# A change to a kernel

A Trainium2 kernel in raw Bass. Each change is traced through the code before it is run; then its result is given, and at the end why.

## The inputs

From the reference program:

~~~python
D_MODEL = 1024
BATCH = 1
SEQ = 512
DEPTH = 1
CTX_LEN = 256
GRID_W = 64
EPS = 1e-6
DN_HEADS = 8
DN_DK = 128
DN_DV = 128
DN_QK = DN_HEADS * DN_DK
DN_V = DN_HEADS * DN_DV
DN_CONV = 3
DN_CHUNK = 64
ATTN_HEADS = 8
ATTN_KV_HEADS = 2
ATTN_GROUP = ATTN_HEADS // ATTN_KV_HEADS
ATTN_DH = 128
ATTN_Q = ATTN_HEADS * ATTN_DH
ATTN_KV = ATTN_KV_HEADS * ATTN_DH
Q_BLOCK = 128
ROPE_THETA = 10000.0
ROPE_FREQS = ATTN_DH // 4
FFN_HIDDEN = 2816
FFN_RES_WEIGHT = 0.5
N_MOD = 9
IN_SIZES = (2 * DN_QK + DN_V, DN_V, 4 * DN_HEADS, ATTN_Q, 2 * ATTN_KV, 2 * D_MODEL)
IN_W = 2 * DN_QK + DN_V + DN_V + 4 * DN_HEADS + ATTN_Q + 2 * ATTN_KV + 2 * D_MODEL
kernel_name = 'hybrid_deltanet_gqa_macaron_prefix_block'
_drawn_inputs = setup_inputs
def setup_inputs(seed: int = 0) -> dict:
    key = jax.random.key(seed)
    ks = jax.random.split(key, 28)
    f32 = jnp.float32
    def nrm(i, shape, std):
        return std * jax.random.normal(ks[i], shape, f32)
    def gain(i, shape):
        return 1.0 + 0.1 * jax.random.normal(ks[i], shape, f32)
    dt = jnp.exp(jax.random.uniform(ks[15], (DEPTH, 2, DN_HEADS), f32, math.log(1e-3), math.log(1e-1)))
    return {
        'x': nrm(0, (BATCH, SEQ, D_MODEL), 1.0),
        'c': nrm(1, (BATCH, D_MODEL), 1.0),
        'ctx': nrm(2, (BATCH, CTX_LEN, D_MODEL), 1.0),
        'c_ctx': nrm(3, (D_MODEL,), 1.0),
        'w_mod': nrm(4, (DEPTH, D_MODEL, N_MOD * D_MODEL), 0.5 * D_MODEL ** -0.5),
        'b_mod': nrm(5, (DEPTH, N_MOD * D_MODEL), 0.01),
        'ffn1_pre': gain(6, (DEPTH, D_MODEL)),
        'ffn1_post': gain(7, (DEPTH, D_MODEL)),
        'ffn1_w_gu': nrm(8, (DEPTH, D_MODEL, 2 * FFN_HIDDEN), D_MODEL ** -0.5),
        'ffn1_w_down': nrm(9, (DEPTH, FFN_HIDDEN, D_MODEL), FFN_HIDDEN ** -0.5),
        'mix_pre': gain(10, (DEPTH, D_MODEL)),
        'mix_post': gain(11, (DEPTH, D_MODEL)),
        'w_in': nrm(12, (DEPTH, D_MODEL, IN_W), D_MODEL ** -0.5),
        'dn_conv': nrm(13, (DEPTH, DN_CONV, 2 * DN_QK + DN_V), DN_CONV ** -0.5),
        'dn_a_log': jnp.log(jax.random.uniform(ks[14], (DEPTH, 2, DN_HEADS), f32, 1.0, 16.0)),
        'dn_dt_bias': dt + jnp.log(-jnp.expm1(-dt)),
        'dn_out_norm': gain(16, (DEPTH, DN_DV)),
        'w_dn_out': nrm(17, (DEPTH, DN_V, D_MODEL), DN_V ** -0.5),
        'attn_q_norm': gain(18, (DEPTH, ATTN_DH)),
        'attn_k_norm': gain(19, (DEPTH, ATTN_DH)),
        'w_attn_out': nrm(20, (DEPTH, ATTN_Q, D_MODEL), ATTN_Q ** -0.5),
        'w_out': nrm(21, (DEPTH, D_MODEL, D_MODEL), D_MODEL ** -0.5),
        'ffn2_pre': gain(22, (DEPTH, D_MODEL)),
        'ffn2_post': gain(23, (DEPTH, D_MODEL)),
        'ffn2_w_gu': nrm(24, (DEPTH, D_MODEL, 2 * FFN_HIDDEN), D_MODEL ** -0.5),
        'ffn2_w_down': nrm(25, (DEPTH, FFN_HIDDEN, D_MODEL), FFN_HIDDEN ** -0.5),
    }
def setup_inputs(seed=0):
    import zlib
    import numpy as np
    out = dict(_drawn_inputs(seed))
    spreads = {}
    factors = {'b_mod': 3.823,
     'ffn1_post': 3.426,
     'attn_q_norm': 8.0,
     'attn_k_norm': 8.0,
     'ffn2_pre': 2.87,
     'ffn2_post': 3.91,
     'dn_out_norm': 3.493}
    for name, (base, spread) in spreads.items():
        noise = np.random.default_rng([zlib.crc32(name.encode()), seed]).standard_normal(out[name].shape)
        drawn = base * np.exp(spread * noise) if base else spread * noise
        out[name] = jnp.asarray(drawn.astype(out[name].dtype))
    for name, factor in factors.items():
        out[name] = (out[name] * factor).astype(out[name].dtype)
    return out
~~~

## The kernel

This version passes the check below. Parts that the changes do not touch are left out, as marked.

~~~python
import numpy as np
import concourse.bass as bass
from concourse import mybir
from concourse.alu_op_type import AluOpType as ALU
from contextlib import ExitStack
ACT = mybir.ActivationFunctionType
AX = mybir.AxisListType
F32 = mybir.dt.float32
F32R = mybir.dt.float32r
P = 128
D = 1024
KT = D // P
CTX, SEQ = 256, 512
T = CTX + SEQ
NC_CTX, NC_X = CTX // P, SEQ // P
NCH = NC_CTX + NC_X
EPS = 1e-6
H = 8
HKV = 2
DH = 128
HID = 2816 // P
FCH = [8, 8, 6]
RING = 4
N_FFN = 2 * HID + 3 * KT
B_FFN1 = 0
B_KV = B_FFN1 + N_FFN
B_Q = B_KV + 5
B_DN = B_Q + H
B_MERGE = B_DN + 4 * H
B_OUT = B_MERGE + 4 * KT
B_FFN2 = B_OUT + KT
NBLK = B_FFN2 + N_FFN
N_MOD = 72
N_MOD0 = 16
DVE_MOD0 = [8, 9, 10, 11, 12, 13]
LEVELS = 7
V_PRE1, V_POST1, V_PREM, V_POSTM, V_PRE2, V_POST2 = range(0, 48, 8)
V_BMOD = 48
V_QN, V_KN, V_DN, V_ALOG, V_DT = range(V_BMOD + N_MOD, V_BMOD + N_MOD + 5)
V_C = V_DT + 1
NV = V_C + 2 * KT
G_CONV, G_BETA, G_GC, G_BEG, G_KD, G_DCY = 0, 9, 21, 33, 45, 57
NG = 69
class Blk:
    def __init__(self, base, it, j):
        at = base + j
        self.n = at + it * 4
        self.raw = at % RING
        self.pair = at % 2
        self.turn = at // 2 + it * 2
        self.load = at // RING + it
        self.base, self.it, self.j = base, it, j
    def ahead(self, d):
        return Blk(self.base, self.it, self.j + d)
def build(nc, W, WMOD, XT, VEC, CONV, CA, CB, OUT, XS, stop=None, dbg=None):
    ctx = ExitStack()
    with ctx:
        base0 = 16512
        def at(name, kb, shape, dt=F32):
            return nc.alloc_sbuf_tensor_at(name, [P] + shape, dt, offset=base0 + int(kb * 1024))
        def sem(name):
            return ctx.enter_context(nc.semaphore(name))
# ... lines 63 to 65 left out
        h_hi = at("h_hi", 32, [KT, T], F32R)
        h_lo = at("h_lo", 56, [KT, T], F32R)
# ... lines 68 to 76 left out
        ident, ones, tri_ge, tri_le, swap = (ca[:, i, :] for i in range(5))
# ... lines 78 to 80 left out
        X = at("X", 100, [KT, T])
        g_hi = at("g_hi", 124, [8, T], F32R)
        g_lo = at("g_lo", 148, [8, T], F32R)
        Y = at("Y", 172, [KT, T])
# ... lines 85 to 109 left out
        q_raw, q_sq, q_rs, q_n = ([b0[:, 0:SEQ], at(f"q_{n}1", 171 + 2 * i, [SEQ])[:]]
                                  for i, (n, b0) in enumerate((("raw", a_raw), ("sq", a_sq), ("rs", a_rs), ("n", a_n))))
# ... lines 112 to 147 left out
        ps = ctx.enter_context(nc.psum_tensor("ps", [P, 8, 512], F32))
        S = {}
        def s(name):
            if name not in S:
                S[name] = sem(name)
            return S[name]
# ... lines 154 to 156 left out
        SQ = {0: 0, 2: 1, 3: 2, 4: 3}
        segs_all = [(0, CTX, 0), (CTX, T, 1)]
        segs_x = [(CTX, T, 1)]
        def bank(blk, seg):
            b = 2 * blk.pair + seg
            return ps[:, b, 0:(CTX, SEQ)[seg]]
        def half(x, lv, odd):
            n = 1 << lv
            return x.rearrange("p c (b e n) -> p c b e n", e=2, n=n)[:, :, :, odd, :]
        def halves(x, lv):
            return x.rearrange("p (c b n) -> p c b n", c=3, n=1 << lv)
        def loop(eng, iters, body, peel=False):
            if iters - peel > 0:
                with eng.Fori(0, iters - peel, 1) as it:
                    body(it)
            if peel:
                body(iters - 1)
        def all_read(eng, blocks):
            for p_ in range(2):
                eng.wait_ge(psum_read[p_], (blocks + 1 - p_) // 2 + 1)
        def ffn_parts(b0):
            b, hid = b0, 0
            for c, n in enumerate(FCH):
                yield "up", b, 2 * n, c, hid
                b += 2 * n
                yield "down", b, KT, c, hid
                b += KT
                hid += n
# ... lines 185 to 202 left out
            def load(n, slot):
                sp.wait_ge(s("w_split"), n - RING + 1)
                sp.dma_start(raw[:, slot], Wv[bass.ds(n, 1)].rearrange("b p k n -> p (b k) n"))\
                  .then_inc(w_loaded[slot], 16)
# ... lines 207 to 222 left out
        def _(g):
# ... lines 224 to 233 left out
            with g.Fori(0, (N_MOD - N_MOD0) // 2 - 1, 1) as it:
                for u in range(2):
                    g.wait_ge(s("mod_part"), it * 2 + (u + 2))
                    g.dma_start(w_mod[:, u], Mv[bass.ds(it * 2 + (N_MOD0 + 2 + u), 1)].rearrange("b p k n -> p (b k) n"))\
                     .then_inc(wmod_loaded[u], 16)
            g.wait_ge(s("mod_part"), N_MOD - N_MOD0 + 1)
            g.wait_ge(s("ss_ready"), 2)
            g.dma_start(cb[:], CB).then_inc(s("cb_loaded"), 16)
            if stop == "ffn1":
                return
            g.wait_ge(s("h_ready"), 2 * KT)
            g.dma_start(XS, X[:, :, CTX:T]).then_inc(s("x_spilled"), 16)
            g.wait_ge(s("x_spilled"), 16)
            def q_copies(it):
                g.wait_ge(s("o_at"), it * 4 + 1)
                for j in range(4):
                    g.wait_ge(s("at_rot"), it * 4 + (j + 3))
                    if j >= 2:
                        g.wait_ge(s("at_s"), it * 16 + 4 * (j - 1))
                    g.tensor_copy(a_q[:, j % 2, :], o_at[:, bass.ds(it * 4 + j, 1), :].rearrange("p a n -> p (a n)"))\
                     .then_inc(s("at_qc"), 1)
# ... lines 255 to 260 left out
            def bc(x):
                return x.unsqueeze(2).to_broadcast([P, x.shape[1], P])
# ... lines 263 to 265 left out
                def level(lv):
                    g.tensor_tensor(d_s[lv % 2][:, 1], d_l[:, 1], masks[:, 1, lv, :].unsqueeze(1).to_broadcast([P, NCH, P]),
                                    ALU.mult).then_inc(s("lvl1"), 1)
# ... lines 269 to 306 left out
        def _(a):
            zero, one, eps, eps_q = (small[:, i:i + 1] for i in range(4))
            def split(b):
                a.wait_ge(w_loaded[b.raw], (b.load + 1) * 16)
                a.activation(w_hi[:, b.pair], raw[:, b.raw], ACT.Copy).then_inc(s("w_hi"), 1)
            def step(b):
                a.wait_ge(s("gemm_done"), b.n + 1)
                if not (isinstance(b.n, int) and b.n + 2 >= NBLK):
                    split(b.ahead(2))
            def read_out(b, dst, seg_list, func=ACT.Copy):
                for lo, hi, sg_ in seg_list:
                    last = a.activation(dst(lo, hi), bank(b, sg_), func)
                last.then_inc(psum_read[b.pair], 1)
            def squares(r, src, lo, ready=None):
                q = SQ[r]
                for k in range(KT):
                    if q or k >= 2:
                        a.wait_ge(s("sq_used"), KT * q + k - 1)
                    if ready is not None:
                        a.wait_ge(s("x_new"), ready + k + 1)
                    a.activation(n_sq[:, k % 2, lo:T], src(k), ACT.Square).then_inc(s("sq_ready"), 1)
            def rstd(r, lo):
                if r in (2, 4):
                    a.wait_ge(s("sq_used"), KT * (SQ[r] + 1))
                else:
                    a.wait_ge(s("ss_ready"), (r + 1) // 2 + 1)
                segs = segs_all if lo == 0 else segs_x
                for l, h_, sg_ in segs:
                    last = a.activation(n_rs[:, l:h_], ps[:, 4 + sg_, 0:h_ - l], ACT.Ln, bias=eps, scale=1.0 / D)
                last.then_inc(s("ln_ready"), 1)
                a.wait_ge(s("ln_ready"), r + 1)
                a.activation(n_rs[:, lo:T], n_rs[:, lo:T], ACT.Exp, scale=-0.5).then_inc(s("rstd"), 1)
            def pre_norm(r, p, lo):
# ... lines 340 to 343 left out
                for k in range(KT):
                    a.wait_ge(s("nrm_ready"), KT * p + k + 1)
                    if k >= 2:
                        a.wait_ge(s("h_ready"), KT * p + k - 1)
                    for l, h_, sg_ in (segs_all if lo == 0 else segs_x):
                        last = a.activation(n_t2[:, k % 2, l:h_], n_t[:, k % 2, l:h_], ACT.Identity,
                                            bias=mod[:, 8 * mi + k, sg_:sg_ + 1], scale=drv[:, 2 * p, k, sg_:sg_ + 1])
                    last.then_inc(s("h_full"), 1)
                    a.wait_ge(s("h_full"), KT * p + k + 1)
                    a.activation(h_hi[:, k, lo:T], n_t2[:, k % 2, lo:T], ACT.Copy).then_inc(s("h_rounded"), 1)
            def ffn(i, b0, seg_list, peel_last):
                lo = seg_list[0][0]
                for kind, b, n, c, hid in ffn_parts(b0):
                    lastpart = peel_last and kind == "down" and c == 2
                    def up(it):
                        for j in range(4):
                            blk = Blk(b, it, j)
                            step(blk)
                            if j % 2 == 0:
                                read_out(blk, lambda l, h_: sg[:, l:h_], seg_list, ACT.Silu)
                            else:
                                a.wait_ge(psum_read[blk.pair], blk.turn + 2)
                                p_ = it * 2 + j // 2
                                a.activation(g_hi[:, bass.ds(p_, 1), lo:T].rearrange("p a n -> p (a n)"), gt[:, lo:T],
                                             ACT.Copy).then_inc(s("g_rounded"), 1)
                    def down(it):
                        for j in range(4):
                            blk = Blk(b, it, j)
                            step(blk)
                            if c == 0:
                                read_out(blk, lambda l, h_: Y[:, bass.ds(it * 4 + j, 1), l:h_].rearrange("p a n -> p (a n)"),
                                         seg_list)
                            if c == len(FCH) - 1:
                                a.wait_ge(psum_read[blk.pair], blk.turn + 2)
                                a.wait_ge(s("ysq_used"), it * 4 + (9 * i + j + 1))
                                a.activation((sg, gt)[j % 2][:, lo:T], Y[:, bass.ds(it * 4 + j, 1), lo:T].rearrange("p a n -> p (a n)"),
                                             ACT.Square).then_inc(s("ysq"), 1)
                    loop(a, n // 4, up if kind == "up" else down, lastpart)
# ... lines 382 to 395 left out
            def item_norm(n, width):
                a.activation(a_sq[:, 0:width], a_raw[:, 0:width], ACT.Square).then_inc(s("at_sq"), 1)
                a.wait_ge(s("at_ss"), n + 1)
                if width == T:
                    a.activation(a_rs[:, 0:CTX], ps[:, 4, 0:CTX], ACT.Ln, bias=eps, scale=1.0 / DH)
                    a.activation(a_rs[:, CTX:T], ps[:, 5, 0:SEQ], ACT.Ln, bias=eps, scale=1.0 / DH).then_inc(s("at_ln"), 1)
                else:
                    a.activation(a_rs[:, 0:SEQ], ps[:, 4, 0:SEQ], ACT.Ln, bias=eps, scale=1.0 / DH).then_inc(s("at_ln"), 1)
                a.wait_ge(s("at_ln"), n + 1)
                a.activation(a_rs[:, 0:width], a_rs[:, 0:width], ACT.Exp, scale=-0.5).then_inc(s("at_rs"), 1)
            for j in range(2):
                blk = Blk(B_KV, 0, j)
                step(blk)
                if j:
                    a.wait_ge(s("at_nrm"), j)
                read_out(blk, lambda l, h_: a_raw[:, l:h_], segs_all)
                a.wait_ge(psum_read[blk.pair], blk.turn + 2)
                item_norm(j, T)
            for j in range(2, 4):
                blk = Blk(B_KV, 0, j)
                step(blk)
                a.wait_ge(s("at_nrm"), 2)
                if j == 3:
                    a.wait_ge(s("at_vt"), 1)
# ... lines 420 to 433 left out
            a.wait_ge(s("ba_gc"), 1)
            a.activation(bgt[:, 1, :], bgt[:, 0, :], ACT.Exp).then_inc(s("ba_x"), 1)
            a.wait_ge(s("ba_gt"), 1)
            for d in range(2):
                a.activation(gall[:, :, G_DCY + 6 * d:G_DCY + 6 * d + 6],
                             ps[:, 6, 96:192].rearrange("p (c e h) -> p e h c", c=NCH, e=2)[:, d], ACT.Exp)\
                 .then_inc(s("ba_x"), 1)
            a.activation(bgt[:, 2, :], bgt[:, 2, :], ACT.Exp).then_inc(s("ba_x"), 1)
            a.wait_ge(s("x_spilled"), 16)
            def q_rstd(n, sl):
                a.wait_ge(s("at_ss"), n + 3)
                a.activation(q_rs[sl], ps[:, 4 + sl, 0:SEQ], ACT.Ln, bias=eps, scale=1.0 / DH).then_inc(s("at_ln"), 1)
                a.wait_ge(s("at_ln"), n + 3)
                a.activation(q_rs[sl], q_rs[sl], ACT.Exp, scale=-0.5).then_inc(s("at_rs"), 1)
            def queries(it):
                for j in range(4):
                    n = it * 4 + j
                    blk = Blk(B_Q, it, j)
                    step(blk)
                    a.wait_ge(s("at_nrm"), n + 1)
                    a.activation(q_raw[j % 2], bank(blk, 1), ACT.Copy).then_inc(psum_read[blk.pair], 1)
                    a.wait_ge(psum_read[blk.pair], blk.turn + 2)
                    a.activation(q_sq[j % 2], q_raw[j % 2], ACT.Square).then_inc(s("at_sq"), 1)
                    if j:
                        q_rstd(it * 4 + (j - 1), (j - 1) % 2)
                q_rstd(it * 4 + 3, 1)
            loop(a, 2, queries)
            a.wait_ge(s("gall"), 1)
            a.wait_ge(s("at_rot"), H + 2)
            def heads(it):
                a.wait_ge(s("o_at"), it * 4 + 1)
                a.activation(a_vc[:], a_v[:, :, bass.ds(it, 1), :].rearrange("p c a n -> p (c a) n"),
                             ACT.Copy).then_inc(s("at_vcur"), 1)
                def evac_pt(i):
                    a.wait_ge(s("at_tr"), it * 16 + (i + 1))
                    t = i % 4
                    a.activation(a_pt[i // 4 % 2][:, :, P * t:P * t + P].rearrange("p (b c) n -> p b c n", b=2),
                                 ps[:, 0:2, 0:384].rearrange("p b (c n) -> p b c n", c=3), ACT.Copy)\
                     .then_inc(s("at_pt"), 1)
                def out_head(j):
                    n = it * 4 + j
                    a.wait_ge(s("at_pv"), n + 1)
                    a.activation(o_at[:, bass.ds(n, 1), :].rearrange("p a n -> p (a n)"), ps[:, 2 + j % 2, 0:SEQ], ACT.Copy)\
                     .then_inc(s("o_at"), 1)
                for i in range(16):
                    t = i % 4
                    a.wait_ge(s("at_max"), it * 16 + (i + 1))
                    a.activation(a_p[:, i % 2, :].rearrange("p (b n) -> p b n", b=2),
                                 ps[:, 4 + 2 * (i % 2):6 + 2 * (i % 2), 0:384],
                                 ACT.Exp, bias=a_m[:, 1, t:t + 1], scale=DH ** -0.5,
                                 accum_out=a_m[:, 2, t:t + 1]).then_inc(s("at_p"), 1)
                    if i:
                        evac_pt(i - 1)
                    if i >= 4 and t == 2:
                        out_head(i // 4 - 1)
                evac_pt(15)
                out_head(3)
# ... lines 491 to 493 left out
            def take(b):
                a.wait_ge(s("gemm_done"), b.n + 1)
                if b.j:
                    a.wait_ge(s("conv"), b.it * 3 + b.j)
                    a.activation(d_up[:, 1:CTX + 1], bank(b, 0), ACT.Copy)
                a.activation(d_up[:, CTX + 3:T + 3], bank(b, 1), ACT.Copy).then_inc(psum_read[b.pair], 1)
                split(b.ahead(2))
# ... lines 501 to 567 left out
            def merge(it):
                for j in range(4):
                    blk = Blk(B_MERGE, it, j)
                    step(blk)
                    dst = (m_a[:], m_s[:, 0, :], m_b[:], m_s[:, 1, :])[j]
                    if j < 2:
                        a.wait_ge(s("merged"), it + 1)
                    if j == 2:
                        a.wait_ge(s("gated"), it * 2 + 1)
                    read_out(blk, lambda l, h_: dst, segs_x, ACT.Sigmoid if j % 2 else ACT.Copy)
                a.wait_ge(s("merged"), it + 2)
                a.activation(m_hi[:, bass.ds(it, 1), :].rearrange("p a n -> p (a n)"), m_b[:], ACT.Copy).then_inc(s("m_rounded"), 1)
            loop(a, KT, merge)
            def out_proj(it):
                for j in range(4):
                    blk = Blk(B_OUT, it, j)
                    step(blk)
                    read_out(blk, lambda l, h_: Y[:, bass.ds(it * 4 + j, 1), l:h_].rearrange("p a n -> p (a n)"), segs_x)
# ... lines 586 to 595 left out
        def _(v):
            def split(b):
                v.wait_ge(s("w_hi"), b.n + 1)
                v.tensor_tensor(w_lo[:, b.pair], raw[:, b.raw], w_hi[:, b.pair].bitcast(F32), ALU.subtract)\
                 .then_inc(s("w_split"), 1)
            def step(b):
                if not (isinstance(b.n, int) and b.n + 2 >= NBLK):
                    split(b.ahead(2))
            def mod_part(done, load, slot):
                v.wait_ge(wmod_loaded[slot], (load + 1) * 16)
                v.wait_ge(s("mod_fold"), done + 1)
                for k in range(KT):
                    for c in range(2):
                        acc = m_part[:, slot, c, :]
                        if k == 0:
                            x = v.tensor_scalar(acc, w_mod[:, slot, k, :], silc[:, k, c:c + 1], None, ALU.mult)
                        else:
                            v.wait_ge(s("mod_acc"), done * 14 + (2 * k + c - 1))
                            x = v.scalar_tensor_tensor(acc, w_mod[:, slot, k, :], silc[:, k, c:c + 1], acc, ALU.mult, ALU.add)
                        if k < KT - 1:
                            x.then_inc(s("mod_acc"), 1)
                x.then_inc(s("mod_part"), 1)
            def mod_sums(u0, u1, bank_):
                bias = vec[:, V_BMOD + u0:V_BMOD + u1].unsqueeze(2).to_broadcast([P, u1 - u0, 2])
                v.tensor_tensor(mod[:, u0:u1, :], ps[:, bank_, 2 * u0:2 * u1].rearrange("p (u c) -> p u c", c=2), bias, ALU.add)\
                 .then_inc(s("mod_out"), 1)
            def derive(i, mi, vcol, add, mul):
                gain = vec[:, vcol:vcol + KT].unsqueeze(2).to_broadcast([P, KT, 2])
                return v.scalar_tensor_tensor(drv[:, i], mod[:, 8 * mi:8 * mi + 8, :], add if add else mul, gain,
                                              ALU.add if add else ALU.mult, ALU.mult)
            def sum_squares(r, lo):
                r = SQ[r]
                for k in range(KT):
                    v.wait_ge(s("sq_ready"), KT * r + k + 1)
                    if k == 0:
                        if r:
                            v.wait_ge(s("sq_used"), KT * r)
                        v.tensor_copy(n_acc[:, lo:T], n_sq[:, 0, lo:T]).then_inc(s("sq_used"), 1)
                    else:
                        v.wait_ge(s("sq_used"), KT * r + k)
                        v.tensor_tensor(n_acc[:, lo:T], n_acc[:, lo:T], n_sq[:, k % 2, lo:T], ALU.add).then_inc(s("sq_used"), 1)
            def pre_norm(r, p, lo):
                v.wait_ge(s("rstd"), r + 1)
                def low(k):
                    v.wait_ge(s("h_rounded"), KT * p + k + 1)
                    v.tensor_tensor(h_lo[:, k, lo:T], n_t2[:, k % 2, lo:T], h_hi[:, k, lo:T].bitcast(F32), ALU.subtract)\
                     .then_inc(s("h_ready"), 1)
                for k in range(KT):
                    if k >= 2:
# ... lines 645 to 649 left out
            def post_norm(r, p, lo):
                v.wait_ge(s("rstd"), r + 1)
                v.wait_ge(s("h_ready"), KT * (p + 1))
                for k in range(KT):
                    if k >= 2:
                        v.wait_ge(s("x_new"), KT * p + k - 1)
                    v.tensor_tensor(n_t[:, k % 2, lo:T], Y[:, k, lo:T], n_rs[:, lo:T], ALU.mult).then_inc(s("yn"), 1)
                    v.wait_ge(s("yn"), KT * p + k + 1)
                    for l, h_, sg_ in (segs_all if lo == 0 else segs_x):
                        last = v.scalar_tensor_tensor(X[:, k, l:h_], n_t[:, k % 2, l:h_], drv[:, 2 * p + 1, k, sg_:sg_ + 1],
                                                      X[:, k, l:h_], ALU.mult, ALU.add)
                    last.then_inc(s("x_new"), 1)
                v.wait_ge(s("x_new"), KT * (p + 1))
            def ffn(i, b0, seg_list, peel_last, mod_from=None):
                lo = seg_list[0][0]
                u0 = mod_from
                pairs = i * HID
                ys = 2 * KT * i
                for kind, b, n, c, hid in ffn_parts(b0):
                    lastpart = peel_last and kind == "down" and c == 2
                    def up(it, b=b, hid=hid, u0=u0):
                        for j in range(4):
                            blk = Blk(b, it, j)
                            if j % 2 == 0:
                                step(blk)
                            else:
                                v.wait_ge(s("gemm_done"), blk.n + 1)
                                v.wait_ge(psum_read[1 - blk.pair], blk.ahead(-1).turn + 2)
                                v.wait_ge(s("g_ready"), it * 2 + (pairs + hid + j // 2 + 1))
                                for l, h_, sg_ in seg_list:
                                    last = v.tensor_tensor(gt[:, l:h_], sg[:, l:h_], bank(blk, sg_), ALU.mult)
                                last.then_inc(psum_read[blk.pair], 1)
                                step(blk)
                                p_ = it * 2 + j // 2
                                v.wait_ge(s("g_rounded"), it * 2 + (pairs + hid + j // 2 + 1))
                                v.tensor_tensor(g_lo[:, bass.ds(p_, 1), lo:T].rearrange("p a n -> p (a n)"), gt[:, lo:T],
                                                g_hi[:, bass.ds(p_, 1), lo:T].rearrange("p a n -> p (a n)").bitcast(F32),
                                                ALU.subtract).then_inc(s("g_ready"), 1)
                            if u0 is not None:
                                mod_part(it * 4 + (u0 + j), it * 2 + (u0 // 2 + j // 2), j % 2)
                    def down(it, b=b, c=c, u0=u0):
                        for j in range(4):
                            blk = Blk(b, it, j)
                            step(blk)
                            if c:
                                v.wait_ge(s("gemm_done"), blk.n + 1)
                                yk = Y[:, bass.ds(it * 4 + j, 1), :].rearrange("p a n -> p (a n)")
                                for l, h_, sg_ in seg_list:
                                    last = v.tensor_tensor(yk[:, l:h_], yk[:, l:h_], bank(blk, sg_), ALU.add)
                                last.then_inc(psum_read[blk.pair], 1)
                            if u0 is not None and j % 2:
                                mod_part(it * 2 + (u0 + j // 2), it + u0 // 2, j // 2)
                            if c == len(FCH) - 1:
                                v.wait_ge(s("ysq"), it * 4 + (KT * i + j + 1))
                                v.wait_ge(s("ysq_used"), it * 4 + (9 * i + j + 2))
                                v.tensor_tensor(y_acc[:, lo:T], y_acc[:, lo:T], (sg, gt)[j % 2][:, lo:T], ALU.add)\
                                 .then_inc(s("ysq_used"), 1)
                    if kind == "down" and c == len(FCH) - 1:
                        v.memset(y_acc[:], 0.0).then_inc(s("ysq_used"), 1)
                    if kind == "down" and c:
                        all_read(v, b - 2 * FCH[c])
                    loop(v, n // 4, up if kind == "up" else down, lastpart)
                    if u0 is not None:
                        u0 += n if kind == "up" else n // 2
                all_read(v, b0 + N_FFN)
            zero, one, eps, eps_q = (small[:, i:i + 1] for i in range(4))
            v.memset(zero, 0.0)
            v.memset(one, 1.0)
            v.memset(eps, EPS)
            v.memset(eps_q, EPS * DH).then_inc(s("small_set"), 1)
            v.memset(m_part[:, 1], 0.0).then_inc(s("mod_part"), 1)
            sum_squares(0, 0)
            v.wait_ge(s("silc"), 1)
            for i, u in enumerate(DVE_MOD0):
                v.wait_ge(s(f"mod0_loaded{u // 4}"), 16)
                for k in range(KT):
                    for c in range(2):
                        acc, w = m0_part[:, i, c, :], w_mod0[u // 4][:, u % 4, P * k:P * k + P]
                        if k == 0:
                            x = v.tensor_scalar(acc, w, silc[:, k, c:c + 1], None, ALU.mult)
                        else:
                            v.wait_ge(s("mod0_acc"), 14 * i + 2 * k + c - 1)
                            x = v.scalar_tensor_tensor(acc, w, silc[:, k, c:c + 1], acc, ALU.mult, ALU.add)
                        if k < KT - 1:
                            x.then_inc(s("mod0_acc"), 1)
                x.then_inc(s("mod0_part"), 1)
            v.wait_ge(s("tables_loaded"), 16)
            v.wait_ge(s("mod_mm"), N_MOD0)
            mod_sums(0, N_MOD0, 7)
            v.wait_ge(s("mod_out"), 1)
            derive(0, 1, V_PRE1, 1.0, None).then_inc(s("drv"), 1)
            split(Blk(0, 0, 0))
            split(Blk(0, 0, 1))
            v.wait_ge(s("drv"), 1)
            pre_norm(0, 0, 0)
            ffn(0, B_FFN1, segs_all, False, 0)
            v.wait_ge(s("mod_fold"), N_MOD - N_MOD0 + 2)
            mod_sums(N_MOD0, N_MOD, 6)
# ... lines 748 to 758 left out
            def item(n, width, gain, dst_x, dst_c=None, bufs=(a_raw, a_rs, a_n), bk=6):
                v.wait_ge(s("at_rs"), n + 1)
                if dst_c is not None:
                    v.scalar_tensor_tensor(dst_c, bufs[0][:, 0:CTX], gain, bufs[1][:, 0:CTX], ALU.mult, ALU.mult)
                o = width - SEQ
                v.scalar_tensor_tensor(bufs[2][:, 0:SEQ], bufs[0][:, o:width], gain, bufs[1][:, o:width], ALU.mult, ALU.mult)\
                 .then_inc(s("at_nrm"), 1)
                v.wait_ge(s("at_nrm"), n + 1)
                if not (isinstance(n, int) and n == 0):
                    v.wait_ge(s("at_rot"), n)
                v.tensor_tensor(a_t1[:], bufs[2][:, 0:SEQ], rope_c, ALU.mult)
                v.wait_ge(s("at_swap"), n + 1)
                v.tensor_tensor(a_t2[:], ps[:, bk, :], rope_s, ALU.mult).then_inc(s("at_t2"), 1)
                v.wait_ge(s("at_t2"), n + 1)
                v.tensor_tensor(dst_x, a_t1[:], a_t2[:], ALU.add).then_inc(s("at_rot"), 1)
            v.wait_ge(s("cb_loaded"), 16)
            for j in range(2):
# ... lines 776 to 800 left out
            def hc_of(t, d):
                return t[:, 48 * d:48 * d + 48].rearrange("p (c h) -> p h c", c=NCH)
# ... lines 803 to 811 left out
            last.then_inc(s("ba_gt"), 1)
            v.wait_ge(s("ba_x"), 1)
            v.wait_ge(s("ba_gc"), 2)
            for d in range(2):
                last = v.tensor_tensor(gall[:, :, G_BEG + 6 * d:G_BEG + 6 * d + 6],
                                       gall[:, :, G_BETA + 6 * d:G_BETA + 6 * d + 6], hc_of(bgt[:, 1], d), ALU.mult)
            v.wait_ge(s("ba_x"), 4)
            for d in range(2):
                last = v.tensor_copy(gall[:, :, G_KD + 6 * d:G_KD + 6 * d + 6], hc_of(bgt[:, 2], d))
            last.then_inc(s("gall"), 1)
            v.wait_ge(s("x_spilled"), 16)
            def queries(it):
                def query(j):
                    n = it * 4 + j
                    item(n + 2, SEQ, vec[:, V_QN:V_QN + 1], o_at[:, bass.ds(n, 1), :].rearrange("p a n -> p (a n)"),
                         bufs=(q_raw[j % 2], q_rs[j % 2], q_n[j % 2]), bk=6 + j % 2)
                for j in range(4):
                    step(Blk(B_Q, it, j))
                    if j:
                        query(j - 1)
                query(3)
            loop(v, 2, queries)
            def heads(it):
                def normalise(i):
                    t = i % 4
                    v.wait_ge(s("at_p"), it * 16 + (i + 1))
                    v.reciprocal(a_m[:, 2, t:t + 1], a_m[:, 2, t:t + 1]).then_inc(s("at_rc"), 1)
                    v.wait_ge(s("at_rc"), it * 16 + (i + 1))
                    v.tensor_scalar(a_p[:, i % 2, :], a_p[:, i % 2, :], a_m[:, 2, t:t + 1], None, ALU.mult)\
                     .then_inc(s("at_pn"), 1)
                for i in range(16):
                    t = i % 4
                    v.wait_ge(s("at_s"), it * 16 + (i + 1))
                    v.tensor_reduce(out=a_m[:, 0, t:t + 1], in_=ps[:, 4 + 2 * (i % 2):6 + 2 * (i % 2), 0:384],
                                    op=ALU.max, axis=AX.XY).then_inc(s("at_mx"), 1)
                    v.wait_ge(s("at_mx"), it * 16 + (i + 1))
                    v.tensor_scalar(a_m[:, 1, t:t + 1], a_m[:, 0, t:t + 1], -DH ** -0.5, None, ALU.mult)\
                     .then_inc(s("at_max"), 1)
                    if i:
                        normalise(i - 1)
                normalise(15)
# ... lines 853 to 855 left out
            def bc(x):
                return x.unsqueeze(2).to_broadcast([P, x.shape[1], P])
            v.wait_ge(s("gall"), 1)
            v.wait_ge(s("d_up0"), 1)
            def tables(h):
                v.tensor_copy(hc[:], gall[:, bass.ds(h, 1), :].rearrange("p a n -> p (a n)")).then_inc(s("hc"), 1)
            def dn_head(h, final):
                b = [Blk(B_DN, h, j) for j in range(4)]
                def conv(j):
                    v.wait_ge(psum_read[b[j].pair], b[j].turn + 2)
                    lo = CTX + 2 if j == 0 else 0
                    n = T + 2 - lo
                    c = d_c[:, j, lo:]
                    tap = [hc[:, 3 * j + i:3 * j + i + 1] for i in range(3)]
                    v.tensor_scalar(c, d_up[:, lo:lo + n], tap[0], None, ALU.mult).then_inc(s("tap"), 1)
                    v.wait_ge(s("tap"), h * 6 + 2 * j + 1)
                    v.scalar_tensor_tensor(c, d_up[:, lo + 1:lo + 1 + n], tap[1], c, ALU.mult, ALU.add).then_inc(s("tap"), 1)
                    v.wait_ge(s("tap"), h * 6 + 2 * j + 2)
                    v.scalar_tensor_tensor(c, d_up[:, lo + 2:lo + 2 + n], tap[2], c, ALU.mult, ALU.add).then_inc(s("conv"), 1)
                    step(b[j])
# ... lines 876 to 895 left out
                def level(lv):
                    v.tensor_tensor(d_s[lv % 2][:, 0], d_l[:, 0], masks[:, 0, lv, :].unsqueeze(1).to_broadcast([P, NCH, P]),
                                    ALU.mult).then_inc(s("lvl0"), 1)
# ... lines 899 to 997 left out
            def out_proj(it):
                for j in range(4):
                    step(Blk(B_OUT, it, j))
# ... lines 1001 to 1008 left out
        def _(pe):
            def mm(out, lhsT, rhs, start=True, stop=True):
                return pe.matmul(out, lhsT, rhs, start=start, stop=stop)
            def gemm(b, hi, lo, seg_list, kt=KT, off=0, ready=None):
                pe.wait_ge(s("w_split"), b.n + 1)
                pe.wait_ge(psum_read[b.pair], b.turn + 1)
                for k in range(kt):
                    if ready is not None:
                        pe.wait_ge(ready[0], ready[1] + k + 1)
                    for i, (w, x) in enumerate(((w_hi, hi), (w_hi, lo), (w_lo, hi))):
                        for l, h_, sg_ in seg_list:
                            last = mm(bank(b, sg_), w[:, b.pair, k, :], x[:, k, l - off:h_ - off],
                                      k == 0 and i == 0, k == kt - 1 and i == 2)
                last.then_inc(s("gemm_done"), 1)
            def mod_fold(done, slot):
                pe.wait_ge(s("mod_part"), done + 1)
                for c in range(2):
                    col = 2 * (N_MOD0 - 1) + c
                    at_ = slice(2 * done + col, 2 * done + col + 1) if isinstance(done, int) else bass.ds(done * 2 + col, 1)
                    last = mm(ps[:, 6, at_], m_part[:, slot, c, :], ones[:, 0:1])
                last.then_inc(s("mod_fold"), 1)
            def sum_squares(r, lo):
                r = SQ[r]
                for k in range(KT):
                    pe.wait_ge(s("sq_ready"), KT * r + k + 1)
                    for l, h_, sg_ in (segs_all if lo == 0 else segs_x):
                        last = mm(ps[:, 4 + sg_, 0:h_ - l], ones, n_sq[:, k % 2, l:h_], k == 0, k == KT - 1)
                    last.then_inc(s("sq_used"), 1)
            def sum_partitions(r, lo):
                if r in SQ:
                    acc = n_acc
                    pe.wait_ge(s("sq_used"), KT * (SQ[r] + 1))
                else:
                    acc = y_acc
                    pe.wait_ge(s("ysq_used"), 10 if r == 1 else 19)
                for l, h_, sg_ in (segs_all if lo == 0 else segs_x):
                    last = mm(ps[:, 4 + sg_, 0:h_ - l], ones, acc[:, l:h_])
                last.then_inc(s("ss_ready"), 1)
            def ffn(i, b0, seg_list, mod_from=None):
                u0 = mod_from
                pairs = i * HID
                for kind, b, n, c, hid in ffn_parts(b0):
                    if kind == "up":
                        def body(it, b=b, u0=u0, c=c):
                            for j in range(4):
                                gemm(Blk(b, it, j), h_hi, h_lo, seg_list, ready=(s("h_ready"), 2 * KT * i) if j == 0 and c == 0 else None)
                                if u0 is not None:
                                    mod_fold(it * 4 + (u0 + j), 1 - j % 2)
                    else:
                        def body(it, b=b, u0=u0, c=c, hid=hid):
                            for j in range(4):
                                gemm(Blk(b, it, j), g_hi, g_lo, seg_list, FCH[c],
                                     ready=(s("g_ready"), pairs + hid + 1) if j == 0 else None)
                                if u0 is not None and j % 2:
                                    mod_fold(it * 2 + (u0 + j // 2), 1 - j // 2)
                    loop(pe, n // 4, body)
                    if u0 is not None:
                        u0 += n if kind == "up" else n // 2
            pe.wait_ge(s("silc"), 1)
            for u in range(N_MOD0):
                if u in DVE_MOD0:
                    continue
                pe.wait_ge(s(f"mod0_loaded{u // 4}"), 16)
                for k in range(KT):
                    last = mm(ps[:, 7, 2 * u:2 * u + 2], w_mod0[u // 4][:, u % 4, P * k:P * k + P], silc[:, k, :],
                              k == 0, k == KT - 1)
                last.then_inc(s("mod_mm"), 1)
            pe.wait_ge(s("ca_loaded"), 16)
            sum_partitions(0, 0)
            for i, u in enumerate(DVE_MOD0):
                pe.wait_ge(s("mod0_part"), i + 1)
                for c in range(2):
                    last = mm(ps[:, 7, 2 * u + c:2 * u + c + 1], m0_part[:, i, c, :], ones[:, 0:1])
                last.then_inc(s("mod_mm"), 1)
            ffn(0, B_FFN1, segs_all, 0)
            mod_fold(N_MOD - N_MOD0, 1)
            sum_partitions(1, 0)
            if stop == "ffn1":
                return
            sum_squares(2, 0)
            for j in range(2):
                gemm(Blk(B_KV, 0, j), h_hi, h_lo, segs_all, ready=(s("h_ready"), KT))
                pe.wait_ge(s("at_sq"), j + 1)
                mm(ps[:, 4, 0:CTX], ones, a_sq[:, 0:CTX])
                mm(ps[:, 5, 0:SEQ], ones, a_sq[:, CTX:T]).then_inc(s("at_ss"), 1)
                if j:
                    pe.wait_ge(s("at_rot"), j)
                pe.wait_ge(s("at_nrm"), j + 1)
                mm(ps[:, 6, :], swap, a_n[:, 0:SEQ]).then_inc(s("at_swap"), 1)
            pe.wait_ge(s("at_rot"), 2)
            for j in range(2, 4):
                blk = Blk(B_KV, 0, j)
                gemm(blk, h_hi, h_lo, segs_all)
                pe.wait_ge(psum_read[blk.pair], blk.turn + 2)
                if j == 3:
                    pe.wait_ge(s("at_vc"), 1)
                for c in range(NCH):
                    last = pe.transpose(ps[:, 6 + c // 3, P * (c % 3):P * (c % 3) + P], a_raw[:, P * c:P * c + P], ident)
                last.then_inc(s("at_vt"), 1)
            gemm(Blk(B_KV, 0, 4), h_hi, h_lo, segs_all)
            pe.wait_ge(s("ba_bx"), 2)
            pe.wait_ge(s("at_vc"), 2)
            for c in range(NCH):
                last = pe.transpose(ps[:, 6 + c // 3, P * (c % 3):P * (c % 3) + P], bx[:, P * c:P * c + P], ident)
            last.then_inc(s("ba_tr"), 1)
            pe.wait_ge(s("ba_bg"), 1)
            mm(ps[:, 6, 0:48], tri_le, bg[:, :, 32:40])
            mm(ps[:, 6, 48:96], tri_ge, bg[:, :, 40:48])
            mm(ps[:, 6, 96:192], ones, bg[:, :, 32:48]).then_inc(s("ba_sum"), 1)
            pe.wait_ge(s("ba_x"), 3)
            def queries(it):
                def q_sum(j):
                    n = it * 4 + j
                    pe.wait_ge(s("at_sq"), n + 3)
                    mm(ps[:, 4 + j % 2, :], ones, q_sq[j % 2]).then_inc(s("at_ss"), 1)
                def q_swap(j):
                    n = it * 4 + j
                    pe.wait_ge(s("at_nrm"), n + 3)
                    mm(ps[:, 6 + j % 2, :], swap, q_n[j % 2]).then_inc(s("at_swap"), 1)
                for j in range(4):
                    gemm(Blk(B_Q, it, j), h_hi, h_lo, segs_x)
                    if j >= 1:
                        q_sum(j - 1)
                    if j >= 2:
                        q_swap(j - 2)
                q_swap(2)
                q_sum(3)
                q_swap(3)
            loop(pe, 2, queries)
            pe.wait_ge(s("at_rot"), H + 2)
            def heads(it):
                pe.wait_ge(s("o_at"), it * 4 + 1)
                def scores(i):
                    j, t = i // 4, i % 4
                    if t == 0:
                        pe.wait_ge(s("at_qc"), it * 4 + (j + 1))
                    if i >= 2:
                        pe.wait_ge(s("at_p"), it * 16 + (i - 1))
                    for k in range(2):
                        last = mm(ps[:, 4 + 2 * (i % 2) + k, 0:384], a_q[:, j % 2, P * t:P * t + P],
                                  a_kt[:, bass.ds(it, 1), 384 * k:384 * k + 384].rearrange("p a n -> p (a n)"))
                    last.then_inc(s("at_s"), 1)
                scores(0)
                scores(1)
                for i in range(16):
                    j, t = i // 4, i % 4
                    pe.wait_ge(s("at_pn"), it * 16 + (i + 1))
                    if i:
                        pe.wait_ge(s("at_pt"), it * 16 + i)
                    for c in range(NCH):
                        last = pe.transpose(ps[:, c // 3, P * (c % 3):P * (c % 3) + P],
                                            a_p[:, i % 2, P * c:P * c + P], ident)
                    last.then_inc(s("at_tr"), 1)
                    if i < 14:
                        scores(i + 2)
                    if t == 3:
                        pe.wait_ge(s("at_pt"), it * 16 + (i + 1))
                        if j == 0:
                            pe.wait_ge(s("at_vcur"), it + 1)
                        if j >= 2:
                            pe.wait_ge(s("o_at"), it * 4 + j)
                        for c in range(NCH):
                            last = mm(ps[:, 2 + j % 2, :], a_vc[:, c], a_pt[j % 2][:, c], c == 0, c == NCH - 1)
                        last.then_inc(s("at_pv"), 1)
            loop(pe, 2, heads)
            if stop == "at":
                return
            pe.wait_ge(s("o_at"), H + 1)
            def dn_gemm(h, j):
                gemm(Blk(B_DN, h, j), h_hi, h_lo, segs_x if j in (0, 3, 4) else segs_all)
            def dn_head(h, final):
                b = [Blk(B_DN, h, j) for j in range(4)]
# ... lines 1181 to 1191 left out
                mm(ps[:, 5, 0:CTX], ones, d_sq[:, SEQ:SEQ + CTX])
                mm(ps[:, 6, :], ones, d_sq[:, SEQ + CTX:]).then_inc(s("d_ss"), 1)
                dn_gemm(h, 3)
                off = [c * P + (2 if c >= NC_CTX else 0) for c in range(NCH)]
                def tokens(i):
                    for c in range(NCH):
                        last = pe.transpose(ps[:, 2 - 2 * i + c // 3, P * (c % 3):P * (c % 3) + P],
                                             d_c[:, 1 + i, off[c]:off[c] + P], ident)
                    last.then_inc(s("d_tok"), 1)
# ... lines 1201 to 1276 left out
                pe.wait_ge(s("od_sq"), h + 1)
                mm(ps[:, 2, :], ones, d_sq[:, 0:SEQ]).then_inc(s("od_ss"), 1)
            dn_gemm(0, 0)
            with pe.Fori(0, H - 1, 1) as h:
# ... lines 1281 to 1284 left out
            def merge(it):
                for j in range(4):
                    hi, lo, off = ((odn_hi, odn_lo, CTX), (h_hi, h_lo, 0), (oat_hi, oat_lo, CTX), (h_hi, h_lo, 0))[j]
                    gemm(Blk(B_MERGE, it, j), hi, lo, segs_x, off=off, ready=(s("o_split"), H * j // 2) if j % 2 == 0 else None)
            loop(pe, KT, merge)
            pe.wait_ge(s("m_ready"), KT)
            def out_proj(it):
                for j in range(4):
                    gemm(Blk(B_OUT, it, j), m_hi, m_lo, segs_x, off=CTX)
# ... lines 1294 to 1298 left out
ORDER = [list(range(NCH)), list(range(NC_CTX))[::-1] + list(range(NC_CTX, NCH))[::-1]]
def _constants():
    i = np.arange(P)
    eye = np.eye(P, dtype=np.float32)
    swap = np.zeros((P, P), np.float32)
# ... lines 1304 to 1314 left out
    pos = np.stack([np.repeat(np.arange(SEQ // 64), 64), np.tile(np.arange(64), SEQ // 64)]).astype(np.float32)
# ... lines 1316 to 1322 left out
def _tiles(w):
    K, N = w.shape
    t = w.reshape(K // P, P, N // P, P).transpose(2, 1, 0, 3)
    if K < D:
        t = np.concatenate([t, np.zeros((N // P, P, KT - K // P, P), w.dtype)], 2)
    return t.reshape(N // P, P, D)
def _ffn_blocks(w_gu, w_down):
    gu = _tiles(w_gu)
    out, hid = [], 0
    for n in FCH:
        pair = np.stack([gu[hid:hid + n], gu[HID + hid:HID + hid + n]], 1)
        out += [pair.reshape(2 * n, P, D), _tiles(w_down[hid * P:(hid + n) * P])]
        hid += n
    return out
def layout(i):
# ... lines 1338 to 1346 left out
    W = np.concatenate(_ffn_blocks(i["ffn1_w_gu"][0], i["ffn1_w_down"][0])
# ... lines 1348 to 1359 left out
    return dict(W=W, WMOD=_tiles(i["w_mod"][0]), XT=np.concatenate([i["ctx"][0], i["x"][0]]).T,
                VEC=vec, CONV=conv, CA=ca, CB=cb)
def kernel(**inputs):
    import concourse.bacc as bacc
    from concourse.bass_utils import run_bass_kernel_spmd as run
    arrays = {k: np.ascontiguousarray(a) for k, a in layout({k: np.asarray(a) for k, a in inputs.items()}).items()}
    nc = bacc.Bacc("TRN2", target_bir_lowering=False, num_devices=1)
    args = [nc.dram_tensor(k, a.shape, F32, kind="ExternalInput").ap() for k, a in arrays.items()]
    out = nc.dram_tensor("out", [D, SEQ], F32, kind="ExternalOutput").ap()
    spill = nc.dram_tensor("x_spill", [P, KT, SEQ], F32, kind="Internal").ap()
    build(nc, *args, out, spill)
    r = run(nc, [arrays], core_ids=[0])
    return np.ascontiguousarray(r.results[0]["out"].T).reshape(1, SEQ, D)
~~~

## The check

Each version is built for the chip and then run in the instruction-level simulator with its race detector on. The run must end, and the outputs must be finite and agree with the reference within bounds. A version can fail by a data race, a semaphore race, a deadlock, NaN or inf, wrong values, a read of memory that it has not written, or a refusal by the build. The simulator fills memory that was never written with NaN and refuses most reads of bytes that still belong to an earlier tile. The race detector takes semaphore waits and drains, with what follows from them, as order. Queue order serves between TensorE's matmuls and transposes, except in the row-tile case below; on another engine it does not order a compute instruction's write after an earlier compute instruction's read, whatever the distance. It also counts as data races, when nothing orders them, two engines on one PSUM bank and 32-partition quadrant, reads included; two matmuls from different row tiles of one tiling mode into one bank and quadrant; and two Pool instructions in which different Q7 cores both read or both write the same 16 partitions, the cores being counted from each operand's start partition. A wait on an engine's compute instruction covers its earlier compute instructions. Most reads of SBUF or PSUM bytes last written under another tensor's name are refused, padding included.

## Change 1, to the kernel above

~~~diff
--- before.py
+++ after.py
@@ -697,13 +697,15 @@
                                 for l, h_, sg_ in seg_list:
                                     last = v.tensor_tensor(yk[:, l:h_], yk[:, l:h_], bank(blk, sg_), ALU.add)
                                 last.then_inc(psum_read[blk.pair], 1)
-                            if u0 is not None and j % 2:
+                            if u0 is not None and j == 1:
                                 mod_part(it * 2 + (u0 + j // 2), it + u0 // 2, j // 2)
                             if c == len(FCH) - 1:
                                 v.wait_ge(s("ysq"), it * 4 + (KT * i + j + 1))
                                 v.wait_ge(s("ysq_used"), it * 4 + (9 * i + j + 2))
                                 v.tensor_tensor(y_acc[:, lo:T], y_acc[:, lo:T], (sg, gt)[j % 2][:, lo:T], ALU.add)\
                                  .then_inc(s("ysq_used"), 1)
+                            if u0 is not None and j == 3:
+                                mod_part(it * 2 + (u0 + j // 2), it + u0 // 2, j // 2)
                     if kind == "down" and c == len(FCH) - 1:
                         v.memset(y_acc[:], 0.0).then_inc(s("ysq_used"), 1)
                     if kind == "down" and c:
@@ -1081,60 +1083,68 @@
                     last = mm(ps[:, 7, 2 * u + c:2 * u + c + 1], m0_part[:, i, c, :], ones[:, 0:1])
                 last.then_inc(s("mod_mm"), 1)
             ffn(0, B_FFN1, segs_all, 0)
+            sum_partitions(1, 0)
             mod_fold(N_MOD - N_MOD0, 1)
-            sum_partitions(1, 0)
             if stop == "ffn1":
                 return
             sum_squares(2, 0)
-            for j in range(2):
-                gemm(Blk(B_KV, 0, j), h_hi, h_lo, segs_all, ready=(s("h_ready"), KT))
+            def k_sum(j):
                 pe.wait_ge(s("at_sq"), j + 1)
                 mm(ps[:, 4, 0:CTX], ones, a_sq[:, 0:CTX])
                 mm(ps[:, 5, 0:SEQ], ones, a_sq[:, CTX:T]).then_inc(s("at_ss"), 1)
+            def k_swap(j):
                 if j:
                     pe.wait_ge(s("at_rot"), j)
                 pe.wait_ge(s("at_nrm"), j + 1)
                 mm(ps[:, 6, :], swap, a_n[:, 0:SEQ]).then_inc(s("at_swap"), 1)
-            pe.wait_ge(s("at_rot"), 2)
-            for j in range(2, 4):
-                blk = Blk(B_KV, 0, j)
-                gemm(blk, h_hi, h_lo, segs_all)
+            def v_tokens(j):
+                blk = Blk(B_KV, 0, 2 + j)
                 pe.wait_ge(psum_read[blk.pair], blk.turn + 2)
-                if j == 3:
+                if j:
                     pe.wait_ge(s("at_vc"), 1)
                 for c in range(NCH):
                     last = pe.transpose(ps[:, 6 + c // 3, P * (c % 3):P * (c % 3) + P], a_raw[:, P * c:P * c + P], ident)
                 last.then_inc(s("at_vt"), 1)
+            gemm(Blk(B_KV, 0, 0), h_hi, h_lo, segs_all, ready=(s("h_ready"), KT))
+            gemm(Blk(B_KV, 0, 1), h_hi, h_lo, segs_all)
+            k_sum(0)
+            gemm(Blk(B_KV, 0, 2), h_hi, h_lo, segs_all)
+            k_swap(0)
+            k_sum(1)
+            gemm(Blk(B_KV, 0, 3), h_hi, h_lo, segs_all)
+            k_swap(1)
+            pe.wait_ge(s("at_rot"), 2)
+            v_tokens(0)
             gemm(Blk(B_KV, 0, 4), h_hi, h_lo, segs_all)
+            v_tokens(1)
+            gemm(Blk(B_Q, 0, 0), h_hi, h_lo, segs_x)
             pe.wait_ge(s("ba_bx"), 2)
             pe.wait_ge(s("at_vc"), 2)
             for c in range(NCH):
                 last = pe.transpose(ps[:, 6 + c // 3, P * (c % 3):P * (c % 3) + P], bx[:, P * c:P * c + P], ident)
             last.then_inc(s("ba_tr"), 1)
+            gemm(Blk(B_Q, 0, 1), h_hi, h_lo, segs_x)
             pe.wait_ge(s("ba_bg"), 1)
             mm(ps[:, 6, 0:48], tri_le, bg[:, :, 32:40])
             mm(ps[:, 6, 48:96], tri_ge, bg[:, :, 40:48])
             mm(ps[:, 6, 96:192], ones, bg[:, :, 32:48]).then_inc(s("ba_sum"), 1)
-            pe.wait_ge(s("ba_x"), 3)
-            def queries(it):
-                def q_sum(j):
-                    n = it * 4 + j
-                    pe.wait_ge(s("at_sq"), n + 3)
-                    mm(ps[:, 4 + j % 2, :], ones, q_sq[j % 2]).then_inc(s("at_ss"), 1)
-                def q_swap(j):
-                    n = it * 4 + j
-                    pe.wait_ge(s("at_nrm"), n + 3)
-                    mm(ps[:, 6 + j % 2, :], swap, q_n[j % 2]).then_inc(s("at_swap"), 1)
-                for j in range(4):
-                    gemm(Blk(B_Q, it, j), h_hi, h_lo, segs_x)
-                    if j >= 1:
-                        q_sum(j - 1)
-                    if j >= 2:
-                        q_swap(j - 2)
-                q_swap(2)
-                q_sum(3)
-                q_swap(3)
-            loop(pe, 2, queries)
+            def q_sum(n):
+                pe.wait_ge(s("at_sq"), n + 3)
+                mm(ps[:, 4 + n % 2, :], ones, q_sq[n % 2]).then_inc(s("at_ss"), 1)
+            def q_swap(n):
+                if n == 0:
+                    pe.wait_ge(s("ba_x"), 3)
+                pe.wait_ge(s("at_nrm"), n + 3)
+                mm(ps[:, 6 + n % 2, :], swap, q_n[n % 2]).then_inc(s("at_swap"), 1)
+            for n in range(H):
+                if n == 4:
+                    q_swap(3)
+                if n + 2 < H:
+                    gemm(Blk(B_Q, 0, n + 2), h_hi, h_lo, segs_x)
+                q_sum(n)
+                if n and n != 4:
+                    q_swap(n - 1)
+            q_swap(H - 1)
             pe.wait_ge(s("at_rot"), H + 2)
             def heads(it):
                 pe.wait_ge(s("o_at"), it * 4 + 1)
~~~

### Trace

1. Hunks, in order.
 - DVE `ffn.down`: the `mod_part` of j==3 moves behind the `y_acc` add; j==1 stays. Touches `m_part`, `w_mod`, `mod_acc`, `mod_part`, `ysq_used`.
 - PE tail of FFN1: `sum_partitions(1, 0)` (banks 4 and 5, `ss_ready`) goes ahead of the last `mod_fold` (bank 6).
 - PE KV section: split into `k_sum`, `k_swap` and `v_tokens`, interleaved with the gemms KV0 to KV4.
 - gemms Q0 and Q1 go in around the bx transposes and the `ba_sum` matmuls.
 - The `queries` loop becomes flat over n=0..7; the wait `ba_x` 3 moves into `q_swap(0)`.

2. Could the later `mod_part` deadlock? Units run 0..55. PE's `mod_fold(d)` waits `mod_part >= d+1`, which is the memset plus units 0..d-1. `mod_part(d)` waits `mod_fold >= d+1`. Wait values such as `psum_read >= 1` for the first block and a final 58 for 57 PE folds show that some counters start at one; the seeding line is left out. After the j=3 gemm, PE folds unit d-1, which is j=1's, still before j=1's add on DVE. The j=3 add waits `ysq`, from an ACT Square that needs `psum_read` and `ysq_used`, neither of which `mod_part` feeds. Unit order is unchanged, so the `done * 14` counts of `mod_acc` hold. No cycle.

3. What did the old order of `sum_partitions(1, 0)` after `mod_fold(56)` carry? It waits `ysq_used >= 10`: seed, memset and eight adds. Banks 4 and 5 were last read by ACT's first Ln, long before. The new consequence is that `ss_ready` 2 no longer implies that fold 56 has read `m_part`. Two users follow.
 - ACT `rstd` writes `n_rs`. `m_part[:, 1]` is set to zero before the first norm and read by fold 0 after it, while `n_rs` is live in that norm, so that slot and `n_rs` cannot share bytes.
 - Pool issues `g.dma_start(cb[:], CB)` after `g.wait_ge(s("mod_part"), N_MOD - N_MOD0 + 1)` and `ss_ready` 2. The first covers the reads of `w_mod`, the second those of `y_acc`. Only if `cb` overlays `m_part` would a race arise. The addresses are left out. In the old order `ss_ready` 2 already implied `mod_part` 57, so two separate waits fit `w_mod` and `y_acc` as the targets. This stays an open residue.
 `mod_sums(N_MOD0, N_MOD, 6)` still waits the full `mod_fold` count.

4. Does KV0 to KV3 progress? gemm(n) needs `w_split >= n+1` and the block n-2 drained.
 - gemm0 and gemm1 go. ACT block 0: `step` splits block 2, reads out, squares (`at_sq` 1). `k_sum(0)` gives `at_ss` 1.
 - gemm2 needs the read of block 0: done before `at_sq` 1.
 - `k_swap(0)`: ACT Exp gives `at_rs` 1, DVE `item` gives `at_nrm` 1. The swap lets DVE reach `at_rot` 1.
 - ACT block 1: `step` (gemm1 done) splits block 3, waits `at_nrm` 1, reads out, `at_sq` 2; `k_sum(1)` follows. It overwrites banks 4 and 5 after ACT's Ln of item 0, which precedes `at_sq` 2 on ACT.
 - gemm3 needs block 1 read and DVE's split of block 3, at latest after item 0, whose swap was issued earlier.
 - `k_swap(1)`: waits `at_rot` 1 and `at_nrm` 2; `at_ss` 2 was given before gemm3. Closed.
 KV1 lost its `h_ready` argument, but KV0 already waited to `h_ready >= 2*KT`.

5. v tokens. `at_rot` 2 frees bank 6. `v_tokens(0)` needs block 2 read by ACT, which waits `at_nrm` 2 only. ACT's j=3 waits `at_vt` 1 before overwriting `a_raw`. gemm4 needs block 2 read and split 4 from step(2); ACT's is printed, DVE's is left out (776–800). `v_tokens(0)` already stands before it, so a DVE step behind `at_vt` 1 would still be served. `v_tokens(1)` waits the block 3 read and `at_vc` 1. gemm4 writes banks 0 and 1, the transposes 6 and 7.
 Does an ACT readout of block 4 still have cover? `gemm_done` of KV4 no longer covers `v_tokens(1)`'s read of `a_raw`. The readout serves `bx`, a separate name, with lines 420–433 and its address left out. No conflict is shown.

6. Q0 and Q1. B_KV is 68, so KV4 has pair 0, Q0=73 pair 1 (bank 3), Q1 pair 0 (bank 1). Q0 needs split 73, from step(KV3), and block 3 drained, which `v_tokens(1)` just waited for. `q_raw[0]` is `a_raw`; ACT's overwrite waits for gemm Q0, still behind `v_tokens(1)`, and the Trainium skill's PSUM page states that matmuls start and complete in program order. Q1 needs KV4 drained and split 74 from step(KV4); ACT's is tied to the block 4 readout, before `ba_bx` 2; DVE's place is left out, and only one behind `ba_sum` would hang. The `ba_sum` matmuls still wait `ba_bg`.

7. Is moving `ba_x` 3 safe? It guards bank 6, read by the ACT Exp of columns 96:192. `q_sum(0)` writes bank 4 only, after `at_sq` 3, which ACT gives after those Exps. The first later write to bank 6 is `q_swap(0)`, behind the moved wait.

8. Query trips by hand.
 - n=0: Q2 needs ACT step(Q0) and its read. `q_sum(0)`: `at_sq` 3.
 - n=1: Q3 needs DVE step(Q1), ahead of query(0), and ACT's read of Q1 (`at_nrm` 2). `q_sum(1)`; `q_swap(0)` on `at_nrm` 3.
 - n=2: Q4 needs DVE step(Q2) after query(0), served by `q_swap(0)`; ACT reads Q2 on `at_nrm` 3. `q_sum(2)` rewrites bank 4 after `at_sq` 5, behind ACT's `q_rstd(0)`. `q_swap(1)`: `at_nrm` 4.
 - n=3: Q5 needs step(Q3) after query(1), served. `q_swap(2)` rewrites bank 6 after `at_nrm` 5, behind DVE's read for query 0.
 - n=4: DVE step(Q4) comes after query(3), which needs `at_swap` 6. `if n == 4: q_swap(3)` supplies it before gemm Q6. `at_nrm` 6 comes from `q_rstd(3)`, whose `at_ss` 6 was given at n=3.
 - n=5: Q7 needs step(Q5), directly after step(Q4). `q_swap(4)` on `at_nrm` 7.
 - n=6, 7: no gemm; sums 6 and 7, swaps 5 and 6, then `q_swap(7)`; `at_nrm` 10 closes it.
 Python ints in `Blk(B_Q, 0, n + 2)` give the same `turn` as it=1 (at//2).

9. Buffer reuse: ACT rewrites `q_sq[0]` at j=2 after waiting `at_ss` 3; DVE rewrites `q_n[0]` in query 2 after `at_swap` 3. Splits for block n+2 follow `gemm_done` n on ACT, and DVE follows through `w_hi`. All ordered by semaphores.

10. Weighing. No fault appears in the printed lines; wait counts and banks meet on every trip. The riskiest new access is gemm Q6 against query 3, closed by `if n == 4: q_swap(3)`. The unseen residues are the address of `cb` against `m_part`, that of `bx`, and DVE's step(KV4). The forecast is that the version will pass.

Verdict before the run: it passes the check (chance of passing: 77 in 100).

### Result

The version passed the check.

## Why change 1 passed

A near version deadlocked:

~~~text
DeadlockException: Deadlock detected!
simulate(): machine quiescent with 9 timeline(s) still parked — deadlock:
  Core 0: PE waits for DVE, DVE waits for PE.
  The program has branches, so an instruction said to be still to come may never run.
  Core 0: PE is stuck at I-7974 (EventSemaphore, just before kernel.py:1013): w_split (Sem116) is 79 and must be >= 80. DVE I-4273 (TensorTensor, kernel.py:599) adds 1 on each pass of its loop, and DVE is stuck in that loop at I-4349; 45 more instructions would add to it.
[cut]
~~~

From that version to this one:

~~~diff
--- before.py
+++ after.py
@@ -1138,8 +1138,10 @@
                 mm(ps[:, 6 + n % 2, :], swap, q_n[n % 2]).then_inc(s("at_swap"), 1)
             for n in range(H):
+                if n == 4:
+                    q_swap(3)
                 if n + 2 < H:
                     gemm(Blk(B_Q, 0, n + 2), h_hi, h_lo, segs_x)
                 q_sum(n)
-                if n:
+                if n and n != 4:
                     q_swap(n - 1)
             q_swap(H - 1)
~~~

The easiest place to break is PE's flattened query loop, which issues gemm Q6 at n=4.

With HID 22, `N_FFN` is 68, so `B_Q` is 73 and Q6 is block 79. `pe.wait_ge(s("w_split"), b.n + 1)` therefore needs 80. DVE makes that split in `step(Blk(B_Q, it, j))` with it=1, j=0, which it reaches only after `query(3)` ending trip 0. Inside `query(3)`, `item(5, ...)` waits `at_swap >= 6`, and `q_swap(3)` supplies the sixth increment.

The near version placed `q_swap(3)` after gemm Q6. Its message fits: PE is parked with `w_split` at 79 against 80, and PE and DVE wait for each other. The message does not name DVE's semaphore at I-4349; it is likely `at_swap`.

`if n == 4: q_swap(3)` before the gemm cuts the cycle, and `if n and n != 4` prevents a second issue. The swap needs `at_nrm` 6, hence `at_ss` 6, given by `q_sum(3)` at n=3, so it does not itself depend on Q6. The kernel before the change had `q_swap(3)` at the end of each trip, ahead of the next trip's gemms.

The deciding rule comes from the code, confirmed by the message: an engine's increment must not stand behind its wait on work that needs it.

On a chip. No chip run of this version is shown, and a pass in the simulator leaves that open.

The trace in hindsight. The forecast was right. Step 8 decided it: DVE's step(Q4) follows query 3, which needs `at_swap` 6, and `q_swap(3)` stands before gemm Q6. The near run confirms that cycle.

Rechecked values include B_Q 73, Q6 as block 79, `at_ss` 6 after `q_sum(3)`, 57 folds against a final wait of 58, and `at_nrm` 10 for the last swap.

Step 4's place for DVE's split of block 3, step 5's on split 72, and step 6's on split 74 rested on left-out lines. The completed run settles that none of them hangs. The doubts over the addresses of `cb` and `bx` end with no race reported by the checker.

To carry over. When a per-trip loop on one engine is flattened and its gemms are issued ahead while another engine keeps its trips, check at the old trip boundary that each increment the other engine needs to finish its trip is issued before the wait on that engine's next-trip work.
